# A change to a kernel

A Trainium2 kernel in raw Bass. Each change is traced through the code before it is run; then its result is given, and at the end why.

## The inputs

From the reference program:

~~~python
D_MODEL = 1024
BATCH = 1
SEQ = 512
DEPTH = 2
CHUNK = 64
EPS = 1e-6
HEAD_DIM = 64
A_HEADS = 8
A_KV_HEADS = 2
A_WINDOW = 128
A_WIN_CHUNKS = A_WINDOW // CHUNK
A_WIDTH = A_HEADS * HEAD_DIM
N_BUCKETS = 32
MAX_DISTANCE = 128
R_HEADS = 4
R_QK_DIM = 64
R_V_DIM = 128
R_WIDTH = R_HEADS * R_V_DIM
S_HEADS = 8
S_HEAD_DIM = 64
S_D_INNER = S_HEADS * S_HEAD_DIM
S_STATE = 64
S_GROUPS = 2
S_CONV = 4
S_XBC = S_D_INNER + 2 * S_GROUPS * S_STATE
D_MIX = A_WIDTH + R_WIDTH + S_D_INNER
IN_SPLITS = (A_HEADS * HEAD_DIM, A_KV_HEADS * HEAD_DIM, A_KV_HEADS * HEAD_DIM,
             R_HEADS * R_QK_DIM, R_HEADS * R_QK_DIM, R_WIDTH, R_WIDTH,
             S_D_INNER, S_XBC, S_HEADS)
D_IN = sum(IN_SPLITS)
FFN_DIM = 2816
FFN_CONV = 3
kernel_name = 'hybrid_swa_retention_ssd_convffn'
_drawn_inputs = setup_inputs
def setup_inputs(seed: int = 0) -> dict:
    key = jax.random.key(seed)
    ks = jax.random.split(key, 20)
    f32 = jnp.float32
    def nrm(k, shape, s):
        return jax.random.normal(k, shape, f32) * s
    x = nrm(ks[0], (BATCH, SEQ, D_MODEL), 1.0)
    w_in = nrm(ks[1], (DEPTH, D_MODEL, D_IN), D_MODEL ** -0.5)
    w_out = nrm(ks[2], (DEPTH, D_MIX, D_MODEL), D_MIX ** -0.5)
    norm_mix_g = 1.0 + nrm(ks[3], (DEPTH, D_MODEL), 0.02)
    norm_ffn_g = 1.0 + nrm(ks[4], (DEPTH, D_MODEL), 0.02)
    final_norm_g = 1.0 + nrm(ks[5], (D_MODEL,), 0.02)
    rel_bias = nrm(ks[6], (N_BUCKETS, A_HEADS), 0.5)
    attn_sinks = nrm(ks[7], (DEPTH, A_HEADS), 0.5)
    ret_gn_g = 1.0 + nrm(ks[8], (DEPTH, R_WIDTH), 0.02)
    ssm_conv_w = nrm(ks[9], (DEPTH, S_CONV, S_XBC), S_CONV ** -0.5)
    ssm_conv_b = nrm(ks[10], (DEPTH, S_XBC), 0.01)
    dt0 = jnp.exp(jax.random.uniform(ks[11], (DEPTH, S_HEADS), f32, math.log(1e-3), math.log(1e-1)))
    ssm_dt_bias = dt0 + jnp.log(-jnp.expm1(-dt0))
    ssm_A_log = jnp.log(jax.random.uniform(ks[12], (DEPTH, S_HEADS), f32, 1.0, 16.0))
    ssm_D = 1.0 + nrm(ks[13], (DEPTH, S_HEADS), 0.1)
    ssm_norm_g = 1.0 + nrm(ks[14], (DEPTH, S_D_INNER), 0.02)
    ffn_w_up = nrm(ks[15], (DEPTH, D_MODEL, 2 * FFN_DIM), D_MODEL ** -0.5)
    ffn_conv_w = nrm(ks[16], (DEPTH, FFN_CONV, FFN_DIM), FFN_CONV ** -0.5)
    ffn_conv_b = nrm(ks[17], (DEPTH, FFN_DIM), 0.01)
    ffn_w_down = nrm(ks[18], (DEPTH, FFN_DIM, D_MODEL), FFN_DIM ** -0.5)
    return {'x': x, 'w_in': w_in, 'w_out': w_out, 'norm_mix_g': norm_mix_g,
            'norm_ffn_g': norm_ffn_g, 'final_norm_g': final_norm_g, 'rel_bias': rel_bias,
            'attn_sinks': attn_sinks, 'ret_gn_g': ret_gn_g, 'ssm_conv_w': ssm_conv_w,
            'ssm_conv_b': ssm_conv_b, 'ssm_dt_bias': ssm_dt_bias, 'ssm_A_log': ssm_A_log,
            'ssm_D': ssm_D, 'ssm_norm_g': ssm_norm_g, 'ffn_w_up': ffn_w_up,
            'ffn_conv_w': ffn_conv_w, 'ffn_conv_b': ffn_conv_b, 'ffn_w_down': ffn_w_down}
def setup_inputs(seed=0):
    import zlib
    import numpy as np
    out = dict(_drawn_inputs(seed))
    spreads = {}
    factors = {'norm_ffn_g': 2.763,
     'final_norm_g': 19.777,
     'attn_sinks': 184.208,
     'ret_gn_g': 5.254,
     'ssm_conv_b': 5.392,
     'ssm_norm_g': 3.806,
     'ffn_conv_b': 8.0,
     'rel_bias': 2.868}
    for name, (base, spread) in spreads.items():
        noise = np.random.default_rng([zlib.crc32(name.encode()), seed]).standard_normal(out[name].shape)
        drawn = base * np.exp(spread * noise) if base else spread * noise
        out[name] = __import__('jax').numpy.asarray(drawn.astype(out[name].dtype))
    for name, factor in factors.items():
        out[name] = (out[name] * factor).astype(out[name].dtype)
    return out
~~~

## The kernel

This version passes the check below. Parts that the changes do not touch are left out, as marked.

~~~python
import math
import concourse.bass as bass
from concourse import mybir
from contextlib import ExitStack
DEPTH = 2
D, S, P = 1024, 512, 128
KD = D // P
FFN = 2816
FT = FFN // P
HALVES = ((0, 12), (12, 10))
BLK = 128
NB = S // BLK
CH = 64
NCH = S // CH
EPS = 1e-6
NEG = -1e30
TINY = 1e-30
SLOTS = 4
POOL_SQUARES = 2
FIRST_LOADS = "x0 w0 x1 x2 x3 w1 x4 x5 w2 x6 x7 w3".split()
U_CONV, U_K, U_V, U_Q, U_RK, U_RQ, U_RV = (0, 1, 2, 3, 5, 7), 4, 6, 8, 12, 14, 16
GROUP = 4
CONV_ORDER = (0, 1, 2, 5, 3, 7)
TOKEN_GROUPS = (U_RK, U_RV)
U_Z, U_RG = (20, 21, 22, 23), (24, 25, 26, 27)
N_IN = 28
U_OUT = N_IN
U_UP = [U_OUT + 24, 0]
U_DN = [U_UP[0] + 2 * HALVES[0][1], 0]
U_UP[1] = U_DN[0] + 8
U_DN[1] = U_UP[1] + 2 * HALVES[1][1]
N_UNITS = U_DN[1] + 8
N_EV = N_UNITS - 2
def unit_tiles():
    return [8] * N_IN + [4] * 24 + [8] * 24 + [12] * 8 + [8] * 20 + [10] * 8
# ... lines 36 to 59 left out
SEGS, UNIT_END, PACK_END, N_SEGS = segments()
N_PACKS = len(PACK_END)
SEG0 = 5
SCHEDULE = (
# ... lines 64 to 70 left out
def step_of(name):
    head = name.rstrip("0123456789")
    return head, int(name[len(head):]) if len(name) > len(head) else 0
BANKS = {
# ... lines 75 to 78 left out
def banks_of(name):
    if name == "FNORM":
        return BANKS["NORM"]
    return BANKS[name] if name in BANKS else BANKS.get(step_of(name)[0], ())
def bank_uses():
    count, number = [0] * 6, {}
    for name in SCHEDULE + ["FNORM"]:
        head, idx = step_of(name)
        banks = banks_of(name)
        for i, b in enumerate(banks):
            if idx == NB - 1 and (head, b) in (("SB", 1), ("RB", 5)):
                continue
            number[(name, i)] = count[b]
            count[b] += 1
    return number, count
BANK_USE, BANK_TOTAL = bank_uses()
ACT_LINKS = 5
DVE_LINKS = 86
KB = 256
OFF = {}
def lay(name, at, size):
    OFF[name] = (at, at + size)
    return at + size
# ... lines 102 to 120 left out
ARENA = _a
# ... lines 122 to 141 left out
def build(nc, a, out):
    f32, f32r = mybir.dt.float32, mybir.dt.float32r
    ALU, ACT, AX = mybir.AluOpType, mybir.ActivationFunctionType, mybir.AxisListType
    with ExitStack() as ctx:
        def sb(name, shape, dt=f32):
            return ctx.enter_context(nc.sbuf_tensor(name, shape, dt))
        def sem(name):
            return ctx.enter_context(nc.semaphore(name))
        x = sb("x", [P, KD, S])
        h_hi, h_lo = sb("h_hi", [P, KD, S], f32r), sb("h_lo", [P, KD, S], f32r)
        m_hi, m_lo = sb("m_hi", [P, 12, S], f32r), sb("m_lo", [P, 12, S], f32r)
        w_raw = sb("w_raw", [P, SLOTS, 512])
        w_hi, w_lo = sb("w_hi", [P, SLOTS, 512], f32r), sb("w_lo", [P, SLOTS, 512], f32r)
# ... lines 155 to 157 left out
        rstd, ssq = sb("rstd", [P, S]), sb("ssq", [P, S])
        sq = sb("sq", [P, 2, S])
# ... lines 160 to 163 left out
        c_all, p_all = sb("consts", [P, sum(CONSTS.values())]), sb("params", [P, sum(PARAMS.values())])
        consts, par = pieces(c_all, CONSTS), pieces(p_all, PARAMS)
        ident, ones = (consts[n] for n in ("ident", "ones"))
        dvec, sinks = (par[n].rearrange("p (l t) -> p l t", t=4) for n in ("D", "sinks"))
        dt_v, dt_e, dt_u, dt_w, dt_a = (sb(n, [P, 32]) for n in ("dt_v", "dt_e", "dt_u", "dt_w", "dt_a"))
        rstdc, vmean = sb("rstdc", [P, NB]), sb("vmean", [P, NB])
        exp_a = sb("exp_a", [P, 8])
        bias = sb("bias", [P, 4, P])
# ... lines 172 to 174 left out
        scratch = nc.dram_tensor("rel_scratch", (8, 64 * 192), f32, kind="Internal").ap()
        cum_rows = nc.dram_tensor("cum_rows", (8, S), f32, kind="Internal").ap()
        exp_rows = nc.dram_tensor("exp_rows", (8, S), f32, kind="Internal").ap()
        def ar(name, *dims):
            lo, hi = OFF[name]
            v = arena[:, lo:hi]
            if len(dims) == 1:
                return v.rearrange("p (a b) -> p a b", a=dims[0])
            if len(dims) == 2:
                return v.rearrange("p (a b c) -> p a b c", a=dims[0], b=dims[1])
            return v
# ... lines 186 to 202 left out
        relw, relh = ar("relh")[0:32, 0:8], ar("relh")[0:32, 8:]
        relt = ar("relt")[0:8, :]
        sq0 = arena[:, 4 * KB:4 * KB + KD * S].rearrange("p (o s) -> p o s", o=KD)
        yt = arena[:, 0:KD * S].rearrange("p (o s) -> p o s", o=KD)
        dense = [ctx.enter_context(nc.psum_tensor(f"dense{i}", [P, 512], f32)) for i in range(2)]
        M = [ctx.enter_context(nc.psum_tensor(f"mix{i}", [P, 512], f32)) for i in range(6)]
        raw_loaded = [sem(f"raw_loaded{i}") for i in range(SLOTS)]
        hi_ready, lo_ready = sem("w_hi_ready"), sem("w_lo_ready")
        run_done = sem("run_done")
        evac, group_evac = sem("unit_evacuated"), sem("group_unit_evacuated")
        m_ready = [sem(f"mix{i}_ready") for i in range(6)]
        m_free = [sem(f"mix{i}_free") for i in range(6)]
        x_loaded, c_loaded = [sem(f"x_loaded{o}") for o in range(KD)], sem("consts_loaded")
        p_loaded, rel_loaded = sem("params_loaded"), sem("rel_loaded")
# ... lines 217 to 219 left out
        h_hi_ready, h_lo_ready = sem("h_hi_ready"), sem("h_lo_ready")
        sq_ready, ssq_added, rstd_ready = sem("sq_ready"), sem("ssq_added"), sem("rstd_ready")
# ... lines 222 to 238 left out
        r_hi, r_lo = sem("ret_hi"), sem("ret_lo")
        f_scaled, f_conv, f_silu = sem("f_scaled"), sem("f_conv"), sem("f_silu")
        f_prod, f_hi, f_lo = sem("f_prod"), sem("f_hi"), sem("f_lo")
        relt_mm, relt_ready, rel_written = sem("relt_mm"), sem("relt_ready"), sem("rel_written")
        bias_loaded, setup_done = sem("bias_loaded"), sem("setup_done")
        y_ready, stored = sem("y_ready"), sem("stored")
        block = ctx.enter_context(nc.Block())
        def bank(b, parts):
            return M[b][:, :].rearrange("p (a c) -> p a c", a=parts)
        def ready(name, i, l):
            return l * BANK_TOTAL[banks_of(name)[i]] + BANK_USE[(name, i)] + 1
        @block.sync
        def _(sp):
            sp.dma_start(p_all[:, :], a["params"]).then_inc(p_loaded, 16)
            sp.dma_start(ar("relh")[0:32, :], a["rel"]).then_inc(rel_loaded, 16)
            for name in FIRST_LOADS:
                i = int(name[1:])
                if name[0] == "x":
                    sp.dma_start(x[:, i, :], a["xT"][i]).then_inc(x_loaded[i], 16)
                else:
                    sp.dma_start(w_raw[:, i, :], a["w"][i]).then_inc(raw_loaded[i], 16)
            sp.dma_start(wdt_raw[:, :], a["wdt"]).then_inc(wdt_loaded, 16)
            sp.dma_start(c_all[:, :], a["consts"]).then_inc(c_loaded, 16)
            def spread_bias():
                sp.wait_ge(relt_ready, 1)
                sp.dma_start(scratch.rearrange("h (q r) -> h q r", r=192)[:, :, 0:191],
                             relt.unsqueeze(1).broadcast_to([8, CH, 191])).then_inc(rel_written, 16)
            def biases():
                sp.wait_ge(rel_written, 16)
                for h in range(8):
                    t, hh = h // 2, h % 2
                    shear = scratch[h:h + 1, 63:63 + CH * 191].rearrange("o (q r) -> (o q) r", r=191)
                    sp.dma_start(bias[64 * hh:64 * hh + 64, t, :], shear[:, 0:P]).then_inc(bias_loaded, 16)
            for l in range(DEPTH):
                def weights(g0, g1):
                    with sp.Fori(g0, g1) as i:
                        for s in range(SLOTS):
                            sp.wait_ge(lo_ready, i * SLOTS + (l * N_PACKS + SLOTS + s + 1))
                            sp.dma_start(w_raw[:, s, :], a["w"][i * SLOTS + (l * N_PACKS + SLOTS + s)])\
                                .then_inc(raw_loaded[s], 16)
                def spread(n):
                    c = slice(BLK * n, BLK * n + BLK)
                    sp.dma_start(lms[:, n % 2].rearrange("p g j s -> p (g j) s"),
                                 cum_rows[:, c].unsqueeze(0).broadcast_to([P, 8, BLK])).then_inc(bc_loaded[n % 2], 16)
                    if n:
                        for g in range(2):
                            sp.dma_start(css[64 * g:64 * g + 64, n % 2],
                                         exp_rows[4 * g:4 * g + 4, c].unsqueeze(0).broadcast_to([64, 4, BLK]))\
                                .then_inc(ec_loaded[n % 2], 16)
                weights(0, 1)
                if l == 0:
                    spread_bias()
                weights(1, 2)
                if l == 0:
                    biases()
                weights(2, 5)
                sp.wait_ge(rows_done, l + 1)
                sp.wait_ge(m_free[5], ready("CM", 1, l) + 1)
                for i, rows in enumerate((cum_rows, exp_rows)):
                    for b in range(NB):
                        sp.dma_start(rows[:, BLK * b:BLK * b + BLK], crows[32 * b:32 * b + 8, i, :])\
                            .then_inc(cum_written, 16)
                sp.wait_ge(cum_written, (l + 1) * (16 * 2 * NB))
                spread(0)
                spread(1)
                weights(5, 7)
                sp.wait_ge(m_ready[4], ready("SB0", 1, l))
                sp.wait_ge(m_ready[5], ready("SB0", 2, l))
                spread(2)
                weights(7, 8)
                sp.wait_ge(m_ready[4], ready("SB1", 1, l))
                sp.wait_ge(m_ready[5], ready("SB1", 2, l))
                spread(3)
                weights(8, N_PACKS // SLOTS)
            for o in range(KD):
                sp.wait_ge(y_ready, o + 1)
                sp.dma_start(out[o], yt[:, o, :]).then_inc(stored, 16)
            sp.wait_ge(stored, 16 * KD)
        @block.gpsimd
        def _(pool):
            nc.gpsimd.memset(tok[:, :], 0.0).then_inc(lo_ready, SLOTS)
            def low(s, pack):
                pool.wait_ge(hi_ready, pack + 1)
                nc.gpsimd.tensor_tensor(w_lo[:, s, :], w_raw[:, s, :], w_hi[:, s, :].bitcast(f32),
                                        ALU.subtract).then_inc(lo_ready, 1)
            for o in range(POOL_SQUARES):
                pool.wait_ge(x_loaded[o], 16)
                nc.gpsimd.tensor_tensor(ssq[:, :] if o == 0 else sq[:, o % 2, :], x[:, o, :], x[:, o, :],
                                        ALU.mult).then_inc(pool_sq_ready, 1)
                low(o, o)
            for s in range(POOL_SQUARES, SLOTS):
                low(s, s)
            def lows(l, g0, g1):
                with pool.Fori(g0, g1) as i:
                    for s in range(SLOTS):
                        low(s, l * N_PACKS + s + i * SLOTS)
            nc.gpsimd.memset(wdt_g[:, :, :], 0.0).then_inc(wdt_zero, 1)
            pool.wait_ge(p_loaded, 16)
            pool.wait_ge(wdt_loaded, 16)
            pool.wait_ge(wdt_zero, 1)
            with pool.Fori(0, DEPTH) as l:
                nc.gpsimd.tensor_tensor(wdt_g[:, :, 0:8],
                                        wdt_raw[:, bass.ds(l * 64, 64)].rearrange("p (k h) -> p k h", h=8),
                                        par["g"][:, bass.ds(l * 2 * KD, KD)].unsqueeze(2).broadcast_to([P, KD, 8]),
                                        ALU.mult).then_inc(wdt_ready, 1)
                at = 1
                for n in range(2):
                    g = (SEGS[U_Z[2 * n + 1] + 2][-1][0] + 1) // SLOTS
                    lows(l, at, g)
                    at = g
                    pool.wait_ge(z_sq, l * 4 + 2 * n + 2)
                    nc.gpsimd.tensor_tensor(sq[:, 0, :], sq[:, 0, :], sq[:, 1, :], ALU.add).then_inc(z_sum, 1)
                lows(l, at, N_PACKS // SLOTS)
                with pool.If(l < DEPTH - 1):
                    for s in range(SLOTS):
                        low(s, l * N_PACKS + (N_PACKS + s))
        @block.scalar
        def _(act):
            links = [0]
            base = [0]
            def link(ins):
                links[0] += 1
                ins.then_inc(achain, 1)
                act.wait_ge(achain, base[0] + links[0])
            def high_tile(e, o):
                nc.scalar.activation(h_hi[:, o, :], x[:, o, :], ACT.Copy,
                                     scale=gcol(e, o)).then_inc(h_hi_ready, 1)
            def square_tile(e, o):
                if o >= 3:
                    act.wait_ge(ssq_added, e * 7 + o - 2)
                dst = ssq[:, :] if o == 0 else sq[:, o % 2, :]
                nc.scalar.activation(dst, x[:, o, :], ACT.Square).then_inc(sq_ready, 1)
            def norm_tile(e, o, l_evac):
                act.wait_ge(evac, l_evac)
                high_tile(e, o)
                square_tile(e, o)
            def rms(e, name, l):
                act.wait_ge(m_ready[1], ready(name, 0, l))
                nc.scalar.activation(rstd[:, :], M[1][:, :], ACT.Ln, scale=1.0 / D,
                                     bias=par["eps"][:, 0:1]).then_inc(m_free[1], 1)
                act.wait_ge(m_free[1], ready(name, 0, l) + 1)
                nc.scalar.activation(rstd[:, :], rstd[:, :], ACT.Exp, scale=-0.5).then_inc(rstd_ready, 1)
            def gcol(e, o):
                return par["g"][:, bass.ds(e * KD + o, 1)]
            nc.scalar.preload_act_table(ACT.Exp)
            act.wait_ge(p_loaded, 16)
            def first_square(o):
                if o >= KD - 2:
                    act.wait_ge(ssq_added, 1)
                dst = sq[:, o % 2, :] if o >= KD - 2 else sq0[:, o, :]
                nc.scalar.activation(dst, x[:, o, :], ACT.Square).then_inc(sq_ready, 1)
            for name in FIRST_LOADS:
                i = int(name[1:])
                if name[0] == "x":
                    act.wait_ge(x_loaded[i], 16)
                    high_tile(0, i)
                else:
                    act.wait_ge(raw_loaded[i], 16)
                    nc.scalar.activation(w_hi[:, i, :], w_raw[:, i, :], ACT.Copy).then_inc(hi_ready, 1)
                if i >= POOL_SQUARES and name[0] == "x":
                    first_square(i)
            act.wait_ge(c_loaded, 16 * N_CONST_LOADS)
            with act.Fori(0, DEPTH) as l:
                base[0] = l * ACT_LINKS
                links[0] = 0
                packs = [SLOTS]
                def hi_pack(slot, group, free):
                    act.wait_ge(raw_loaded[slot], (l * (N_PACKS // SLOTS) + group + 1) * 16)
                    act.wait_ge(run_done, l * N_SEGS + (SEG0 + free))
                    nc.scalar.activation(w_hi[:, slot, :], w_raw[:, slot, :], ACT.Copy).then_inc(hi_ready, 1)
                def hi_to(last):
                    while packs[0] <= last:
                        p = packs[0]
                        hi_pack(p % SLOTS, p // SLOTS, PACK_END[p - SLOTS])
                        packs[0] += 1
                def conv_silu(n):
                    t = U_CONV.index(n)
                    dst = bcT[:, t, :] if t < 2 else xs[:, t - 2, :]
                    act.wait_ge(conv_summed, l * 6 + CONV_ORDER.index(n) + 1)
                    nc.scalar.activation(dst, dst, ACT.Silu).then_inc(conv_done, 1)
                def split_from(dst, src, done):
                    nc.scalar.activation(dst, src, ACT.Copy).then_inc(done, 1)
                for name in SCHEDULE:
                    step, n = step_of(name)
                    if step == "NORM":
                        rms(0, name, l)
                    elif step == "G":
                        hi_to(SLOTS + n)
                    elif step in ("GQ", "GV"):
                        hi_to(2 * (U_RK if step == "GQ" else U_RV) + SLOTS + n)
                    elif step in ("LQ", "LV"):
                        if n == GROUP - 1:
# ... lines 431 to 435 left out
                    elif step == "D":
                        awaited = n in U_CONV + U_Z + U_RG or n >= U_OUT + 16
                        hi_to(SEGS[n][-1][0] + 2)
                        if awaited:
# ... lines 440 to 444 left out
                        elif n in U_Z:
                            t = U_Z.index(n)
                            act.wait_ge(evac, unit)
                            zt = pad[:, n % 2, 3:3 + S]
                            nc.scalar.activation(zt, zt, ACT.Silu).then_inc(z_silu, 1)
                        elif n in U_RG:
                            t = U_RG.index(n)
# ... lines 452 to 549 left out
                for half, (g0, ng) in enumerate(HALVES):
# ... lines 551 to 573 left out
                    for n in range(U_DN[half], U_DN[half] + 8):
                        hi_to(SEGS[n][-1][0] + 2)
                        if half == 1 and n < U_DN[1] + KD - 1:
                            norm_tile(l * 2 + 2, n - U_DN[1], l * N_EV + n + 1)
                act.wait_ge(evac, l * N_EV + (N_UNITS - 1) + 1)
                square_tile(l * 2 + 2, KD - 1)
                with act.If(l < DEPTH - 1):
# ... lines 581 to 585 left out
        def _(dve):
            V = nc.vector
            links = [0]
            base = [0]
            def link(ins):
                links[0] += 1
                ins.then_inc(dchain, 1)
                dve.wait_ge(dchain, base[0] + links[0])
            def gcol(e, o):
                return par["g"][:, bass.ds(e * KD + o, 1)]
            for i in range(6):
                V.memset(rstd[:, i:i + 1], 0.0).then_inc(m_free[i], 1)
            V.memset(rstd[:, 6:7], 0.0).then_inc(evac, 2)
            V.memset(rstd[:, 7:8], 0.0).then_inc(sq_ready, POOL_SQUARES)
            for i in range(2):
                link(V.memset(pad[:, i, 0:3], 0.0))
            dve.wait_ge(relt_mm, 1)
            V.tensor_copy(relt, dense[0][0:8, 0:191]).then_inc(relt_ready, 1)
            dve.wait_ge(p_loaded, 16)
            def low_tile(e, o):
                dve.wait_ge(h_hi_ready, e * 8 + o + 1)
                V.scalar_tensor_tensor(h_lo[:, o, :], x[:, o, :], gcol(e, o), h_hi[:, o, :].bitcast(f32),
                                       ALU.mult, ALU.subtract).then_inc(h_lo_ready, 1)
            def sum_tile(e, o):
                dve.wait_ge(sq_ready, e * 8 + o + 1)
                if o > 1:
                    dve.wait_ge(ssq_added, e * 7 + o - 1)
                V.tensor_tensor(ssq[:, :], ssq[:, :], sq[:, o % 2, :], ALU.add).then_inc(ssq_added, 1)
            def norm_tile(e, o):
                low_tile(e, o)
                if o:
                    sum_tile(e, o)
            def first_sum(o):
                if o < POOL_SQUARES:
                    dve.wait_ge(pool_sq_ready, o + 1)
                dve.wait_ge(sq_ready, o + 1)
                if o > 1:
                    dve.wait_ge(ssq_added, o - 1)
                src = sq[:, o % 2, :] if o < POOL_SQUARES else sq0[:, o, :]
                V.tensor_tensor(ssq[:, :], ssq[:, :], src, ALU.add).then_inc(ssq_added, 1)
            for o in range(KD):
                low_tile(0, o)
                if o > 2:
                    first_sum(o - 2)
            dve.wait_ge(c_loaded, 16 * N_CONST_LOADS)
            link(V.tensor_copy(ones_r[:, :], ones[:, :]))
            with dve.Fori(0, DEPTH) as l:
                base[0] = l * DVE_LINKS
                links[0] = 3
                for o in (KD - 2, KD - 1):
                    sum_tile(l * 2, o)
                def lo_from(dst, src, hi, done):
                    V.tensor_tensor(dst, src, hi.bitcast(f32), ALU.subtract).then_inc(done, 1)
                def conv(n):
                    t = U_CONV.index(n)
                    dst = bcT[:, t, :] if t < 2 else xs[:, t - 2, :]
                    taps = par["sconv"]
                    i = CONV_ORDER.index(n) % 2
                    link(V.tensor_scalar(dst, pad[:, i, 3:3 + S], taps[:, bass.ds(l * 30 + t * 5 + 3, 1)],
                                         taps[:, bass.ds(l * 30 + t * 5 + 4, 1)], ALU.mult, ALU.add))
                    for k in (2, 1, 0):
                        ins = V.scalar_tensor_tensor(
                            dst, pad[:, i, k:k + S], taps[:, bass.ds(l * 30 + t * 5 + k, 1)],
                            dst, ALU.mult, ALU.add)
                        if k:
                            link(ins)
                    ins.then_inc(conv_summed, 1)
                token_banks = (M[2], M[3], dense[0], dense[1])
                V.memset(ak[:, 0:CH], 0.0)
                V.memset(av[:, 0:CH], 0.0)
                for name in SCHEDULE:
                    step, n = step_of(name)
                    if step == "U":
                        if n == 0:
                            dve.wait_ge(rstd_ready, l * 2 + 1)
                        dve.wait_ge(run_done, l * N_SEGS + (SEG0 + UNIT_END[n]))
                        row = pad[:, CONV_ORDER.index(n) % 2, 3:3 + S]
                        if n < 2:
                            V.tensor_tensor(row, dense[n][:, :], rstd[:, :], ALU.mult).then_inc(evac, 1)
                            dve.wait_ge(evac, l * N_EV + n + 3)
                        else:
                            V.tensor_tensor(row, M[n][:, :], rstd[:, :], ALU.mult).then_inc(group_evac, 1)
                            dve.wait_ge(group_evac, l * 2 + n - 1)
                        conv(n)
                    elif step == "D":
                        dve.wait_ge(run_done, l * N_SEGS + (SEG0 + UNIT_END[n]))
                        d = dense[n % 2]
                        row = pad[:, n % 2, 3:3 + S]
# ... lines 674 to 684 left out
                        if n >= N_IN:
                            o = (n - N_IN) % 8
                            V.tensor_tensor(x[:, o, :], d[:, :], x[:, o, :], ALU.add).then_inc(evac, 1)
                            if n > N_IN + 16:
                                norm_tile(l * 2 + 1, o - 1)
# ... lines 690 to 742 left out
                            V.tensor_tensor(cbm[:, g], bank(2 + g, NB), consts["causal"][:, :].unsqueeze(1)
                                            .broadcast_to([P, NB, P]), ALU.mult).then_inc(m_free[2 + g], 1)
                    elif step == "SA":
                        def heads(t, at):
                            return t[:, at:at + 8].unsqueeze(2).broadcast_to([P, 8, 64])
# ... lines 748 to 841 left out
                            if c == 0:
                                dve.wait_ge(a_hi, l * 8 + 2 * n + 2)
                            V.tensor_tensor(m_lo[:, 4:8, at:at + CH], src,
                                            m_hi[:, 4:8, at:at + CH].bitcast(f32), ALU.subtract)\
                                .then_inc(m_free[av_bank] if c else a_lo, 1)
                    elif step == "QE":
                        if n:
                            dve.wait_ge(rot_done, l * 4 + n)
                        dve.wait_ge(run_done, l * N_SEGS + (SEG0 + UNIT_END[U_RK + n]))
                        src = token_banks[n][:, :].rearrange("p (h d) -> p h d", h=8)
                        dst = qk[:, n, :].rearrange("p (h d) -> p h d", h=8)
                        tmp = rot[:, :].rearrange("p (h d) -> p h d", h=8)
                        cos, sin = (consts[c].rearrange("p (b d) -> p b d", b=NB)[:, n, :].unsqueeze(1)
# ... lines 855 to 859 left out
                        V.scalar_tensor_tensor(tmp[:, :, 32:64], src[:, :, 0:32], rstdc[:, n:n + 1],
                                               sin[:, :, 32:64].broadcast_to([P, 8, 32]),
                                               ALU.mult, ALU.mult).then_inc(evac, 1)
                        dve.wait_ge(evac, l * N_EV + U_RK + n + 1)
                        V.tensor_tensor(qk[:, n, :], qk[:, n, :], rot[:, :], ALU.add).then_inc(rot_done, 1)
                    elif step == "VE":
                        if n:
                            dve.wait_ge(evac, l * N_EV + U_RV + n)
                        dve.wait_ge(run_done, l * N_SEGS + (SEG0 + UNIT_END[U_RV + n]))
                        src = token_banks[n][:, :].rearrange("p (h d) -> p h d", h=4)
                        link(V.tensor_reduce(vmean[:, :], src, AX.X, ALU.add))
                        link(V.tensor_scalar(vmean[:, :], vmean[:, :], rstdc[:, n:n + 1], 1.0 / P, ALU.mult, ALU.mult))
                        V.scalar_tensor_tensor(vtok[:, n], src, rstdc[:, n:n + 1],
                                               vmean[:, :].unsqueeze(2).broadcast_to([P, 4, P]),
                                               ALU.mult, ALU.subtract).then_inc(evac, 1)
                    elif step == "RA":
                        dec = consts["decin"][:, :].rearrange("p (t j s) -> p t j s", t=2, j=2)
# ... lines 877 to 917 left out
                for half, (g0, ng) in enumerate(HALVES):
                    k0 = links[0]
                    e0 = UNIT_END[U_UP[half] - 1]
                    with dve.Fori(0, ng) as i:
# ... lines 922 to 932 left out
                        V.scalar_tensor_tensor(fy, fpad[:, 0:S], par["fconv"][:, bass.ds(fi * 4, 1)],
                                               fy, ALU.mult, ALU.add).then_inc(f_conv, 1)
                        dve.wait_ge(run_done, l * N_SEGS + (SEG0 + e0 + 4) + i * 4)
                        V.tensor_tensor(fb, dense[1][:, :], rstd[:, :], ALU.mult).then_inc(evac, 1)
                        dve.wait_ge(evac, l * N_EV + (U_UP[half] + 2) + i * 2)
                        dve.wait_ge(f_silu, fi + 1)
                        V.tensor_tensor(fg, fs, fb, ALU.mult).then_inc(f_prod, 1)
                        dve.wait_ge(f_prod, fi + 1)
                        dve.wait_ge(f_hi, fi + 1)
                        V.tensor_tensor(m_lo[:, bass.ds(i, 1), :], fg.unsqueeze(1),
                                        m_hi[:, bass.ds(i, 1), :].bitcast(f32), ALU.subtract).then_inc(f_lo, 1)
                    links[0] = k0 + ng
                    for n in range(U_DN[half], U_DN[half] + 8):
                        o = n - U_DN[half]
                        dve.wait_ge(run_done, l * N_SEGS + (SEG0 + UNIT_END[n]))
                        V.tensor_tensor(x[:, o, :], dense[n % 2][:, :], x[:, o, :], ALU.add).then_inc(evac, 1)
                        if half == 1 and o:
                            low_tile(l * 2 + 2, o - 1)
                        if half == 1 and 1 < o < KD - 1:
                            sum_tile(l * 2 + 2, o - 1)
                with dve.If(l < DEPTH - 1):
                    low_tile(l * 2 + 2, KD - 1)
                assert links[0] == 3 + DVE_LINKS, links
            dve.wait_ge(rstd_ready, 2 * DEPTH + 1)
            for o in range(KD):
                V.scalar_tensor_tensor(yt[:, o, :], x[:, o, :], par["g"][:, 2 * DEPTH * KD + o:2 * DEPTH * KD + o + 1],
                                       rstd[:, :], ALU.mult, ALU.mult).then_inc(y_ready, 1)
        @block.tensor
        def _(pe):
            T = nc.tensor
            def mm(dst, lhsT, rhs, start=True, stop=True):
                return T.matmul(dst, lhsT, rhs, start=start, stop=stop)
            pe.wait_ge(rel_loaded, 16)
            mm(dense[0][0:8, 0:191], relw, relh).then_inc(relt_mm, 1)
            mm(dense[1][0:8, 0:8], relw, relw).then_inc(run_done, SEG0)
            pe.wait_ge(relt_ready, 1)
            def last_run(d, run, src_hi, src_lo, wait_for_tile):
                slot, pack, t0, k0, m = run
                pe.wait_ge(hi_ready, pack + 1)
                hi = [w_hi[:, slot, P * (t0 + j):P * (t0 + j) + P] for j in range(m)]
                lo = [w_lo[:, slot, P * (t0 + j):P * (t0 + j) + P] for j in range(m)]
                for j in range(m - 1):
                    wait_for_tile(k0 + j)
                    mm(d, hi[j], src_hi(k0 + j), start=k0 + j == 0, stop=False)
                    mm(d, hi[j], src_lo(k0 + j), start=False, stop=False)
                pe.wait_ge(lo_ready, pack + 1 + SLOTS)
                for j in range(m - 1):
                    mm(d, lo[j], src_hi(k0 + j), start=False, stop=False)
                wait_for_tile(k0 + m - 1)
                mm(d, hi[-1], src_hi(k0 + m - 1), start=False, stop=False)
                mm(d, lo[-1], src_hi(k0 + m - 1), start=False, stop=False)
                mm(d, hi[-1], src_lo(k0 + m - 1), start=False, stop=True).then_inc(run_done, 1)
            def unit(bankno, number, runs, src_hi, src_lo, wait_for_tile=None):
                pe.wait_ge(evac, number + 1)
                d = dense[bankno][:, :]
                last = runs[-1][3] + runs[-1][4] - 1
                for slot, pack, t0, k0, m in runs:
                    if wait_for_tile is not None and k0 + m - 1 == last and m > 1:
                        last_run(d, runs[-1], src_hi, src_lo, wait_for_tile)
                        continue
                    pe.wait_ge(hi_ready, pack + 1)
                    for j in range(m):
                        w = w_hi[:, slot, P * (t0 + j):P * (t0 + j) + P]
# ... lines 996 to 1005 left out
                    ins.then_inc(run_done, 1)
            def h_tile(event):
                def wait(k):
                    pe.wait_ge(h_hi_ready, event * 8 + k + 1)
                    pe.wait_ge(h_lo_ready, event * 8 + k + 1)
                return wait
            h_src = (lambda k: h_hi[:, k, :], lambda k: h_lo[:, k, :])
            def m_src(t0):
                return (lambda k: m_hi[:, t0 + k, :], lambda k: m_lo[:, t0 + k, :])
            def norm(e, name, l):
                pe.wait_ge(c_loaded, 16 * N_CONST_LOADS)
                pe.wait_ge(ssq_added, e * 7 + 7)
                take(name, 0, l)
                mm(M[1][:, :], ones[:, :], ssq[:, :]).then_inc(m_ready[1], 1)
            def take(name, i, l):
                pe.wait_ge(m_free[banks_of(name)[i]], ready(name, i, l))
            with pe.Fori(0, DEPTH) as l:
                def dense_unit(n, src, wait_for_tile=None):
                    runs = [(p % SLOTS, l * N_PACKS + p, t0, k0, m) for p, t0, k0, m in SEGS[n]]
                    unit(n % 2, l * N_EV + n - 2, runs, *src, wait_for_tile)
                token_banks = (M[2], M[3], dense[0], dense[1])
                group_banks = (dense[0], dense[1], M[2], M[3])
                def group_mm(u, k, low, start=False, stop=False):
                    w = (w_lo if low else w_hi)[:, k % SLOTS, P * u:P * u + P]
                    d = group_banks[u][:, :]
                    ins = mm(d, w, h_hi[:, k, :], start, stop)
                    return ins if low else mm(d, w, h_lo[:, k, :], False, False)
                def group_pack(k):
                    h_tile(l * 2)(k)
                    pe.wait_ge(hi_ready, l * N_PACKS + k + 1)
                    for u in range(GROUP):
                        if k == 0 and u < 2:
                            pe.wait_ge(evac, l * N_EV + u + 1)
                        elif k == 0:
                            pe.wait_ge(m_free[u], l * BANK_TOTAL[u] + 1)
                        group_mm(u, k, False, start=k == 0)
                    pe.wait_ge(lo_ready, l * N_PACKS + k + 1 + SLOTS)
                    for u in range(GROUP):
                        ins = group_mm(u, k, True)
                    ins.then_inc(run_done, 1)
                def group_high(u):
                    for k in range(SLOTS, KD):
                        h_tile(l * 2)(k)
                        pe.wait_ge(hi_ready, l * N_PACKS + k + 1)
                        group_mm(u, k, False)
                def group_low(u):
                    for k in range(SLOTS, KD):
                        pe.wait_ge(lo_ready, l * N_PACKS + k + 1 + SLOTS)
                        ins = group_mm(u, k, True, stop=k == KD - 1)
                    ins.then_inc(run_done, 1)
                def group_last(u):
                    for k in range(SLOTS, KD):
                        group_mm(u, k, False)
                        group_mm(u, k, True, stop=k == KD - 1).then_inc(run_done, 1)
                def token_mm(t, k, low, start=False, stop=False):
                    w = (w_lo if low else w_hi)[:, k % SLOTS, :]
                    c = slice(BLK * t, BLK * t + BLK)
                    d = token_banks[t][:, :]
                    ins = mm(d, h_hi[:, k, c], w, start, stop)
                    return ins if low else mm(d, h_lo[:, k, c], w, False, False)
                def token_pack(u, k):
                    pe.wait_ge(hi_ready, l * N_PACKS + 2 * u + k + 1)
                    for t in range(NB):
                        if k == 0 and u == U_RK and t < 2:
                            take("AT0", t, l)
                        elif k == 0:
                            pe.wait_ge(evac, l * N_EV + u + t + 1 - GROUP)
                        token_mm(t, k, False, start=k == 0)
                    pe.wait_ge(lo_ready, l * N_PACKS + 2 * u + k + 1 + SLOTS)
                    for t in range(NB):
                        ins = token_mm(t, k, True)
                    ins.then_inc(run_done, 1)
# ... lines 1078 to 1090 left out
                def ret_tile(k):
                    pe.wait_ge(r_lo, l * 4 + k + 1)
# ... lines 1093 to 1297 left out
                    def up(u, i):
                        runs = [(2 * u + s, l * N_PACKS + (p0 + 2 * u + s) + i * 4, 0, 4 * s, 4) for s in range(2)]
                        unit(u, l * N_EV + (U_UP[half] - 2 + u) + i * 2, runs, *h_src,
                             h_tile(l * 2 + 1) if half == 0 and u == 0 else None)
                    def g_tile(k):
                        if k in (0, ng - 1):
                            pe.wait_ge(f_lo, l * FT + (g0 + ng - 1 + (k > 0)))
# ... lines 1305 to 1315 left out
            take("NORM", 0, DEPTH)
            pe.wait_ge(ssq_added, DEPTH * 14 + KD - 3)
            mm(M[1][:, :], ones[:, :], ssq[:, :], True, False)
            for o in (KD - 2, KD - 1):
                pe.wait_ge(sq_ready, DEPTH * 16 + o + 1)
                ins = mm(M[1][:, :], ones[:, :], sq[:, o % 2, :], False, o == KD - 1)
            ins.then_inc(m_ready[1], 1)
CONSTS = {"ident": P, "ones": P, "sel": 8, "causal": P, "cos": 64 * NB, "sin": 64 * NB,
          "decin": 4 * P, "qdec": 2 * P, "kdec": 4, "gch": 2}
PARAMS = {"g": (2 * DEPTH + 1) * KD, "sconv": DEPTH * 30, "sng": DEPTH * 4, "gng": DEPTH * 4,
          "fconv": DEPTH * FT * 4, "D": DEPTH * 4, "sinks": DEPTH * 4, "dtb": DEPTH * 8, "alog": DEPTH * 8, "eps": 1}
N_CONST_LOADS = 1
def pieces(tile, widths):
    at, views = 0, {}
    for n, w in widths.items():
        views[n] = tile[:, at:at + w]
        at += w
    return views
def constants():
# ... lines 1335 to 1342 left out
    ang = np.tile(ang.astype(np.float64), (2, 1)).reshape(64, NB, P).transpose(2, 1, 0)
# ... lines 1344 to 1348 left out
    scale = 64 ** -0.5
# ... lines 1350 to 1359 left out
    rel = np.arange(-127, 64)
# ... lines 1361 to 1379 left out
    def unit(w, out_cols):
        tiles.extend(w[P * k:P * k + P][:, out_cols] for k in range(w.shape[0] // P))
# ... lines 1382 to 1400 left out
    tiles.extend(np.zeros((P, P), np.float32) for _ in range(4 * SLOTS))
    t = np.stack(tiles).reshape(-1, 4, P, P)
    return np.ascontiguousarray(t.transpose(0, 2, 1, 3)).reshape(-1, P, 512)
def lay_out(i):
    import numpy as np
    def arr(n):
        return np.asarray(i[n])
    def by_feature(v):
        return np.ascontiguousarray(v.reshape(v.shape[0], -1, P).transpose(2, 0, 1)).reshape(P, -1)
# ... lines 1410 to 1428 left out
    for n, v in (("dtb", "ssm_dt_bias"), ("alog", "ssm_A_log")):
        p[n] = np.tile(arr(v).reshape(1, -1), (P, 1))
# ... lines 1431 to 1433 left out
def kernel(**inputs):
# ... lines 1435 to 1440 left out
    a = {n: nc.dram_tensor("in_" + n, v.shape, f32, kind="ExternalInput").ap() for n, v in arrays.items()}
    out = nc.dram_tensor("out_y", (KD, P, S), f32, kind="ExternalOutput").ap()
# ... lines 1443 to 1447 left out
~~~

## The check

Each version is built for the chip and then run in the instruction-level simulator with its race detector on. The run must end, and the outputs must be finite and agree with the reference within bounds. A version can fail by a data race, a semaphore race, a deadlock, NaN or inf, wrong values, a read of memory that it has not written, or a refusal by the build. The simulator fills memory that was never written with NaN and refuses most reads of bytes that still belong to an earlier tile.

## Change 1, to the kernel above

~~~diff
--- before.py
+++ after.py
@@ -17,7 +17,8 @@
 TINY = 1e-30
 SLOTS = 4
 POOL_SQUARES = 2
-FIRST_LOADS = "x0 w0 x1 x2 x3 w1 x4 x5 w2 x6 x7 w3".split()
+FIRST_LOADS = "x0 w0 x1 w1 x2 x3 w2 x4 x5 w3 x6 x7".split()
+WARM = 6
 U_CONV, U_K, U_V, U_Q, U_RK, U_RQ, U_RV = (0, 1, 2, 3, 5, 7), 4, 6, 8, 12, 14, 16
 GROUP = 4
 CONV_ORDER = (0, 1, 2, 5, 3, 7)
@@ -242,6 +243,8 @@
         relt_mm, relt_ready, rel_written = sem("relt_mm"), sem("relt_ready"), sem("rel_written")
         bias_loaded, setup_done = sem("bias_loaded"), sem("setup_done")
         y_ready, stored = sem("y_ready"), sem("stored")
+        g_loaded, late_loaded, zeroed = sem("g_loaded"), sem("late_consts_loaded"), sem("zeroed")
+        root_ready = sem("root_ready")
         block = ctx.enter_context(nc.Block())
         def bank(b, parts):
             return M[b][:, :].rearrange("p (a c) -> p a c", a=parts)
@@ -249,16 +252,12 @@
             return l * BANK_TOTAL[banks_of(name)[i]] + BANK_USE[(name, i)] + 1
         @block.sync
         def _(sp):
-            sp.dma_start(p_all[:, :], a["params"]).then_inc(p_loaded, 16)
-            sp.dma_start(ar("relh")[0:32, :], a["rel"]).then_inc(rel_loaded, 16)
-            for name in FIRST_LOADS:
-                i = int(name[1:])
-                if name[0] == "x":
-                    sp.dma_start(x[:, i, :], a["xT"][i]).then_inc(x_loaded[i], 16)
-                else:
-                    sp.dma_start(w_raw[:, i, :], a["w"][i]).then_inc(raw_loaded[i], 16)
+            sp.dma_start(x[:, 0, :], a["xT"][0]).then_inc(x_loaded[0], 16)
+            sp.dma_start(p_all[:, 0:G_COLS], a["params"][:, 0:G_COLS]).then_inc(g_loaded, 16)
+            for i in range(1, KD):
+                sp.dma_start(x[:, i, :], a["xT"][i]).then_inc(x_loaded[i], 16)
             sp.dma_start(wdt_raw[:, :], a["wdt"]).then_inc(wdt_loaded, 16)
-            sp.dma_start(c_all[:, :], a["consts"]).then_inc(c_loaded, 16)
+            sp.dma_start(c_all[:, 0:EARLY], a["consts"][:, 0:EARLY]).then_inc(c_loaded, 16)
             def spread_bias():
                 sp.wait_ge(relt_ready, 1)
                 sp.dma_start(scratch.rearrange("h (q r) -> h q r", r=192)[:, :, 0:191],
@@ -287,6 +286,7 @@
                                 .then_inc(ec_loaded[n % 2], 16)
                 weights(0, 1)
                 if l == 0:
+                    sp.dma_start(c_all[:, EARLY:], a["consts"][:, EARLY:]).then_inc(late_loaded, 16)
                     spread_bias()
                 weights(1, 2)
                 if l == 0:
@@ -316,6 +316,7 @@
             sp.wait_ge(stored, 16 * KD)
         @block.gpsimd
         def _(pool):
+            nc.gpsimd.memset(m_hi[:, 0, :].bitcast(f32), 0.0).then_inc(zeroed, 1)
             nc.gpsimd.memset(tok[:, :], 0.0).then_inc(lo_ready, SLOTS)
             def low(s, pack):
                 pool.wait_ge(hi_ready, pack + 1)
@@ -333,7 +334,7 @@
                     for s in range(SLOTS):
                         low(s, l * N_PACKS + s + i * SLOTS)
             nc.gpsimd.memset(wdt_g[:, :, :], 0.0).then_inc(wdt_zero, 1)
-            pool.wait_ge(p_loaded, 16)
+            pool.wait_ge(g_loaded, 16)
             pool.wait_ge(wdt_loaded, 16)
             pool.wait_ge(wdt_zero, 1)
             with pool.Fori(0, DEPTH) as l:
@@ -380,8 +381,13 @@
                 nc.scalar.activation(rstd[:, :], rstd[:, :], ACT.Exp, scale=-0.5).then_inc(rstd_ready, 1)
             def gcol(e, o):
                 return par["g"][:, bass.ds(e * KD + o, 1)]
-            nc.scalar.preload_act_table(ACT.Exp)
-            act.wait_ge(p_loaded, 16)
+            act.dma_start(w_raw[:, 0, :], a["w"][0]).then_inc(raw_loaded[0], 16)
+            act.dma_start(ar("relh")[0:32, :], a["rel"]).then_inc(rel_loaded, 16)
+            for i in range(1, SLOTS):
+                act.dma_start(w_raw[:, i, :], a["w"][i]).then_inc(raw_loaded[i], 16)
+            act.dma_start(p_all[:, G_COLS:], a["params"][:, G_COLS:]).then_inc(p_loaded, 16)
+            nc.scalar.preload_act_table(ACT.Silu)
+            act.wait_ge(g_loaded, 16)
             def first_square(o):
                 if o >= KD - 2:
                     act.wait_ge(ssq_added, 1)
@@ -397,7 +403,7 @@
                     nc.scalar.activation(w_hi[:, i, :], w_raw[:, i, :], ACT.Copy).then_inc(hi_ready, 1)
                 if i >= POOL_SQUARES and name[0] == "x":
                     first_square(i)
-            act.wait_ge(c_loaded, 16 * N_CONST_LOADS)
+            act.wait_ge(p_loaded, 16)
             with act.Fori(0, DEPTH) as l:
                 base[0] = l * ACT_LINKS
                 links[0] = 0
@@ -421,7 +427,10 @@
                 for name in SCHEDULE:
                     step, n = step_of(name)
                     if step == "NORM":
-                        rms(0, name, l)
+                        act.wait_ge(m_ready[1], ready(name, 0, l))
+                        nc.scalar.activation(rstd[:, :], M[1][:, :], ACT.Sqrt, scale=1.0 / D,
+                                             bias=par["eps"][:, 0:1]).then_inc(m_free[1], 1)
+                        nc.scalar.preload_act_table(ACT.Silu)
                     elif step == "G":
                         hi_to(SLOTS + n)
                     elif step in ("GQ", "GV"):
@@ -593,15 +602,14 @@
                 dve.wait_ge(dchain, base[0] + links[0])
             def gcol(e, o):
                 return par["g"][:, bass.ds(e * KD + o, 1)]
-            for i in range(6):
+            for i in (1, 2, 3, 5):
                 V.memset(rstd[:, i:i + 1], 0.0).then_inc(m_free[i], 1)
+            V.memset(rstd[:, 8:9], 0.0).then_inc(run_done, SEG0)
             V.memset(rstd[:, 6:7], 0.0).then_inc(evac, 2)
             V.memset(rstd[:, 7:8], 0.0).then_inc(sq_ready, POOL_SQUARES)
             for i in range(2):
                 link(V.memset(pad[:, i, 0:3], 0.0))
-            dve.wait_ge(relt_mm, 1)
-            V.tensor_copy(relt, dense[0][0:8, 0:191]).then_inc(relt_ready, 1)
-            dve.wait_ge(p_loaded, 16)
+            dve.wait_ge(g_loaded, 16)
             def low_tile(e, o):
                 dve.wait_ge(h_hi_ready, e * 8 + o + 1)
                 V.scalar_tensor_tensor(h_lo[:, o, :], x[:, o, :], gcol(e, o), h_hi[:, o, :].bitcast(f32),
@@ -621,19 +629,28 @@
                 dve.wait_ge(sq_ready, o + 1)
                 if o > 1:
                     dve.wait_ge(ssq_added, o - 1)
-                src = sq[:, o % 2, :] if o < POOL_SQUARES else sq0[:, o, :]
-                V.tensor_tensor(ssq[:, :], ssq[:, :], src, ALU.add).then_inc(ssq_added, 1)
+                src = sq[:, o % 2, :] if o < POOL_SQUARES or o >= KD - 2 else sq0[:, o, :]
+                V.tensor_tensor(ssq[:, :] if o == KD - 1 else M[0][:, :],
+                                ssq[:, :] if o == 1 else M[0][:, :], src, ALU.add).then_inc(ssq_added, 1)
             for o in range(KD):
                 low_tile(0, o)
+                if o == 0:
+                    dve.wait_ge(relt_mm, 1)
+                    V.tensor_copy(relt, M[4][0:8, 0:191]).then_inc(relt_ready, 1)
+                    dve.wait_ge(relt_ready, 1)
+                    V.memset(rstd[:, 4:5], 0.0).then_inc(m_free[4], 1)
                 if o > 2:
                     first_sum(o - 2)
+            for o in (KD - 2, KD - 1):
+                first_sum(o)
+            dve.wait_ge(ssq_added, KD - 1)
+            V.memset(rstd[:, 0:1], 0.0).then_inc(m_free[0], 1)
             dve.wait_ge(c_loaded, 16 * N_CONST_LOADS)
             link(V.tensor_copy(ones_r[:, :], ones[:, :]))
+            dve.wait_ge(p_loaded, 16)
             with dve.Fori(0, DEPTH) as l:
                 base[0] = l * DVE_LINKS
                 links[0] = 3
-                for o in (KD - 2, KD - 1):
-                    sum_tile(l * 2, o)
                 def lo_from(dst, src, hi, done):
                     V.tensor_tensor(dst, src, hi.bitcast(f32), ALU.subtract).then_inc(done, 1)
                 def conv(n):
@@ -657,6 +674,8 @@
                     step, n = step_of(name)
                     if step == "U":
                         if n == 0:
+                            dve.wait_ge(m_free[1], ready("NORM", 0, l) + 1)
+                            V.reciprocal(rstd[:, :], rstd[:, :]).then_inc(rstd_ready, 1)
                             dve.wait_ge(rstd_ready, l * 2 + 1)
                         dve.wait_ge(run_done, l * N_SEGS + (SEG0 + UNIT_END[n]))
                         row = pad[:, CONV_ORDER.index(n) % 2, 3:3 + S]
@@ -845,6 +864,8 @@
                                             m_hi[:, 4:8, at:at + CH].bitcast(f32), ALU.subtract)\
                                 .then_inc(m_free[av_bank] if c else a_lo, 1)
                     elif step == "QE":
+                        if n == 0:
+                            dve.wait_ge(late_loaded, 16)
                         if n:
                             dve.wait_ge(rot_done, l * 4 + n)
                         dve.wait_ge(run_done, l * N_SEGS + (SEG0 + UNIT_END[U_RK + n]))
@@ -952,6 +973,8 @@
                             sum_tile(l * 2 + 2, o - 1)
                 with dve.If(l < DEPTH - 1):
                     low_tile(l * 2 + 2, KD - 1)
+                    for o in (KD - 2, KD - 1):
+                        sum_tile(l * 2 + 2, o)
                 assert links[0] == 3 + DVE_LINKS, links
             dve.wait_ge(rstd_ready, 2 * DEPTH + 1)
             for o in range(KD):
@@ -962,10 +985,11 @@
             T = nc.tensor
             def mm(dst, lhsT, rhs, start=True, stop=True):
                 return T.matmul(dst, lhsT, rhs, start=start, stop=stop)
+            pe.wait_ge(zeroed, 1)
+            for _ in range(WARM):
+                mm(M[5][:, :], m_hi[:, 0, 0:P], m_hi[:, 0, :])
             pe.wait_ge(rel_loaded, 16)
-            mm(dense[0][0:8, 0:191], relw, relh).then_inc(relt_mm, 1)
-            mm(dense[1][0:8, 0:8], relw, relw).then_inc(run_done, SEG0)
-            pe.wait_ge(relt_ready, 1)
+            mm(M[4][0:8, 0:191], relw, relh).then_inc(relt_mm, 1)
             def last_run(d, run, src_hi, src_lo, wait_for_tile):
                 slot, pack, t0, k0, m = run
                 pe.wait_ge(hi_ready, pack + 1)
@@ -1030,15 +1054,27 @@
                     d = group_banks[u][:, :]
                     ins = mm(d, w, h_hi[:, k, :], start, stop)
                     return ins if low else mm(d, w, h_lo[:, k, :], False, False)
+                def first_pack():
+                    pe.wait_ge(h_hi_ready, l * 16 + 1)
+                    pe.wait_ge(hi_ready, l * N_PACKS + 1)
+                    w = [w_hi[:, 0, P * u:P * u + P] for u in range(GROUP)]
+                    for u in range(GROUP):
+                        if u < 2:
+                            pe.wait_ge(evac, l * N_EV + u + 1)
+                        else:
+                            pe.wait_ge(m_free[u], l * BANK_TOTAL[u] + 1)
+                        mm(group_banks[u][:, :], w[u], h_hi[:, 0, :], True, False)
+                    pe.wait_ge(h_lo_ready, l * 16 + 1)
+                    for u in range(GROUP):
+                        mm(group_banks[u][:, :], w[u], h_lo[:, 0, :], False, False)
                 def group_pack(k):
-                    h_tile(l * 2)(k)
-                    pe.wait_ge(hi_ready, l * N_PACKS + k + 1)
-                    for u in range(GROUP):
-                        if k == 0 and u < 2:
-                            pe.wait_ge(evac, l * N_EV + u + 1)
-                        elif k == 0:
-                            pe.wait_ge(m_free[u], l * BANK_TOTAL[u] + 1)
-                        group_mm(u, k, False, start=k == 0)
+                    if k == 0:
+                        first_pack()
+                    else:
+                        h_tile(l * 2)(k)
+                        pe.wait_ge(hi_ready, l * N_PACKS + k + 1)
+                        for u in range(GROUP):
+                            group_mm(u, k, False)
                     pe.wait_ge(lo_ready, l * N_PACKS + k + 1 + SLOTS)
                     for u in range(GROUP):
                         ins = group_mm(u, k, True)
@@ -1325,6 +1361,8 @@
 PARAMS = {"g": (2 * DEPTH + 1) * KD, "sconv": DEPTH * 30, "sng": DEPTH * 4, "gng": DEPTH * 4,
           "fconv": DEPTH * FT * 4, "D": DEPTH * 4, "sinks": DEPTH * 4, "dtb": DEPTH * 8, "alog": DEPTH * 8, "eps": 1}
 N_CONST_LOADS = 1
+G_COLS = PARAMS["g"]
+EARLY = sum(CONSTS[n] for n in ("ident", "ones", "sel", "causal"))
 def pieces(tile, widths):
     at, views = 0, {}
     for n, w in widths.items():
~~~

### Trace

1. The diff, hunk by hunk.
- `FIRST_LOADS` is reordered and `WARM = 6` is new. New semaphores are `g_loaded`, `late_loaded`, `zeroed` and `root_ready`.
- SP: x0 goes first, then params columns 0:G_COLS, x1..x7, wdt, and consts 0:EARLY. Consts EARLY: follow after `weights(0, 1)`.
- Pool: memset of `m_hi[:, 0, :]` increments `zeroed`; the params wait becomes `g_loaded`.
- ACT: issues w0..w3, relh and the rest of params. It waits `g_loaded`, then `p_loaded` in place of `c_loaded`. NORM becomes Sqrt.
- DVE: the initial memsets cover `m_free` 1, 2, 3, 5. `run_done` receives SEG0 from a memset of `rstd[:, 8:9]`. relt is read from M[4]. The first sum of squares accumulates in M[0]. `m_free[4]` and `m_free[0]` are released late. A reciprocal is added in U0, a `late_loaded` wait in QE0, and sums 6 and 7 move to the end of the loop body.
- PE: six warm matmuls into M[5], relt into M[4], and `first_pack`.
- Constants: G_COLS and EARLY.

2. Column splits. `g` is the first PARAMS entry, so G_COLS = 5*8 = 40 covers all of it. Pool, `high_tile` and `low_tile` read only `g` before `p_loaded`. `eps` and `sconv` are read inside the loops, after `act.wait_ge(p_loaded, 16)` and `dve.wait_ge(p_loaded, 16)`. EARLY = 128+128+8+128 = 392. cos and sin are read in QE, after `dve.wait_ge(late_loaded, 16)`; decin in RA is read on the same engine. Late constants read by ACT or PE, if any, stand in omitted lines.

3. ACT no longer waits `c_loaded`. At NORM it waits `m_ready[1]`, and the PE's `norm` waits `c_loaded` first, so later ACT reads of early constants are covered.

4. Weight loads from two queues. Does SP's second increment of `raw_loaded[s]` mix with ACT's? SP waits lo_ready >= 4+s+1, which needs Pool's low of pack s. That needs hi_ready s+1, which ACT gives only after raw_loaded[s] >= 16. The full 16 has arrived before the second DMA is issued, which is the completion rule in the Trainium skill's "DMA: Bandwidth & Descriptors".

5. Startup deadlock? ACT issues every load before it waits. Pool's `zeroed` needs nothing. The PE runs the warm matmuls and relt once rel_loaded = 16. DVE finishes `low_tile(0, 0)` after ACT's first high tile, waits `relt_mm`, copies, and raises `m_free[4]`. ACT at x6 waits ssq_added >= 1. That comes from `first_sum(1)`, which needs h_hi_ready 4, pool_sq_ready 2 and sq_ready 2. x3 precedes x6 and Pool needs only x0, x1 and w0, so no cycle forms.

6. Warm matmuls: `m_hi[:, 0, :]` is zeroed before the read through `zeroed`. M[5] is written without a take, but only the PE has touched it, and its next user is again the PE, in order. relt in M[4] is read by DVE, then `relt_ready` is awaited, then `m_free[4]` reaches 1. Dense[0] and dense[1] no longer need the removed `relt_ready` wait.

7. `run_done`: 5 from DVE, then PE increments. The first PE increment follows `pe.wait_ge(evac, 1)`, and evac's 2 comes from the memset queued after the `run_done` one. Thresholds keep their old base.

8. Sums in M[0]. o=1: M[0] = ssq + sq[1]. o=2..5: M[0] += sq0[o]. o=6: M[0] += sq[0]. o=7: ssq = M[0] + sq[1]. Each has one PSUM input and fp32 output, as the Trainium skill's "PSUM — Partial Sum Buffer" allows. Each trip from o=2 waits ssq_added >= o-1, which closes the read after write. x7 overwrites sq[1] only after ssq_added >= 1. There are seven increments, so `norm` at e=0 sees 7. For l=0, sums 6 and 7 of event 2 run in the `If`, giving 14+7 = 21 before NORM of layer 1. At l=1 they are skipped, and the final PE code uses sq_ready itself and waits 28+5.

9. `first_pack`: h_hi_ready l*16+1 equals event 2l, tile 0. Each bank gets start=True on the hi product, then the h_lo product, then group_low. The order is sound.

10. NORM: ACT writes sqrt into rstd and increments m_free[1]. DVE waits ready+1, takes the reciprocal in place and increments rstd_ready, then waits l*2+1. The count stays two per layer, with the ffn one from `rms`. The order of DVE steps before U0 is in omitted lines.

11. The memsets used as carriers write columns of rstd. Is each ordered before ACT's `nc.scalar.activation(rstd[:, :], M[1][:, :], ACT.Sqrt` of layer 0? Columns 1, 2, 3, 5, 6, 7, 8 are first on the DVE queue. Column 4 comes before `first_sum(1)`. All of those precede the seventh ssq_added increment on a strict FIFO engine, and the PE awaits that increment before the matmul that raises m_ready[1].

12. Column 0 differs. `dve.wait_ge(ssq_added, KD - 1)` is followed by `V.memset(rstd[:, 0:1], 0.0).then_inc(m_free[0], 1)`. The seventh increment comes before this memset. The PE's `norm` waits c_loaded, ssq_added >= 7 and m_free[1] >= 1; m_free[1] was raised at the start. The matmul sets m_ready[1], and ACT then writes all of rstd, column 0 included. None of these waits needs the memset's completion. The only signal it gives is m_free[0], and the next DVE increment, dchain from `ones_r`, is not awaited by ACT in the printed lines.

13. Could another PE wait supply it? G packs use dense[0], dense[1], M[2] and M[3], awaiting evac, m_free[2] and m_free[3]. h_lo_ready 8 comes from `low_tile(0, 7)`, before the memset. A take of M[0] ahead of NORM would order the pair, and the BANKS and SCHEDULE lines are omitted. Releasing M[0] only at the end of the sums suits a bank not needed before NORM. Before the change, column 0 was cleared at the queue's head and had the order of step 11.

14. In time the small memset very likely lands long before the 512-column fp32 matmul and the Sqrt finish, so values would be right. As ordering, two engines write `rstd[:, 0:1]` with no semaphore between them. Were the memset late, token column 0 would lose its root.

15. Weighing: counts, banks and loads close. The one open pair is DVE's column 0 memset against ACT's Sqrt in layer 0, a write-write data race unless an omitted step takes M[0] before NORM. The forecast is a report from the race detector, with a pass left open by that omitted schedule.

Verdict before the run: it fails with a data race (chance of passing: 42 in 100).

### Result

The version failed with a data race.

~~~text
RaceCondition: Single-core race (core 0)
WRITE(rstd) without proper synchronization with prior op WRITE(rstd) which is DVE instruction #27, but this WRITE is only synchronized with DVE instructions through #26.
Prior Instruction I-2289 : DVE Memset wait:S[ssq_added]>=7 out=[dt.float32@rstd_set:[[512, 128], [1, 1]]] mode=Const constant=0  update:S[mix0_free]++1
Current Instruction I-752 : ACT Activation wait:S[mix1_ready]>=R[Activation_tmp_749] out=[dt.float32@rstd_set:[[512, 128], [1, 512]]] in=[dt.float32@mix1_set:[[512, 128], [1, 512]], dt.float32@params_set+340:[[341, 128], [1, 1]], 0.0009765625, 0] func=ActivationFunctionType.Sqrt  update:S[mix1_free]++1
~~~

## Trying a fix

Steps 12 to 15 found it: prior DVE #27 is the `rstd[:, 0:1]` memset, current is ACT's Sqrt, ordered only through #26, the seventh sum. A repair must put that memset before `m_ready[1]`; its own `m_free[0]` increment, awaited in `norm`, does so without moving any write.

~~~diff
--- before.py
+++ after.py
@@ -1040,4 +1040,5 @@
                 pe.wait_ge(c_loaded, 16 * N_CONST_LOADS)
                 pe.wait_ge(ssq_added, e * 7 + 7)
+                pe.wait_ge(m_free[0], 1)
                 take(name, 0, l)
                 mm(M[1][:, :], ones[:, :], ssq[:, :]).then_inc(m_ready[1], 1)
~~~

The matmul in `norm` then follows the memset's `m_free[0]` increment, and ACT's Sqrt follows that matmul through `m_ready[1]`. The memset needs no `norm`, so no cycle forms, and later norms find the count already reached. Later releases of M[0] likely follow takes that need the first one, so no semaphore race is expected. The main risk is a second fault in an omitted reader of `rstd` or of the late constants. Chance of passing: 80 in 100.

The patched version passed the check.

The run confirms the cause: with `pe.wait_ge(m_free[0], 1)` in `norm`, the check passes; it was not run on a chip. The wait cures the fault. It gives up only the freedom of layer 0's first `norm` to run before that memset, since later calls find the count reached. ACT could instead await `m_free[0]` before its Sqrt, so the try's "must put that memset before `m_ready[1]`" is too strict: as long as it writes `rstd`, the memset only has to be ordered before the Sqrt. The forecast's "likely" about later releases of M[0] is a guess at left-out lines.

## Why change 1 failed

On the DVE, whose queue is strict FIFO, a semaphore increment on a compute instruction orders what its own instruction and earlier ones on that queue wrote, not what the next one writes. Before the change the column 0 memset stood at the head of the DVE queue, ahead of every sum that `norm` awaits.

The code leaves the order unenforced on a chip too. If the memset landed between the Sqrt and `V.reciprocal`, column 0 would be the reciprocal of zero; that was not run.

The trace in hindsight. The forecast was right. Step 12 decided it with "None of these waits needs the memset's completion", and step 11 rightly cleared the other eight carrier columns. The result settles the doubt of step 13, which rested on the omitted BANKS and SCHEDULE lines: no take of M[0] orders the pair before the Sqrt. The patched version supplies a wait on M[0]'s release there. Step 14's "very likely lands long before" is a timing guess that no run tests. Step 8's "Each has one PSUM input" is false for o=1, which reads `ssq` and `sq[:, 1, :]`, both in SBUF; the rule allows at most one PSUM input, so its conclusion stands. Step 9 names `group_low` where the first pack's low-weight product is issued by `group_mm(u, k, True)` in `group_pack`; the order it finds still holds.

To carry over. When a write is moved later in its queue, even a dummy one that only carries a semaphore increment, check its target bytes again: an increment issued before it, even by the instruction just ahead, does not order it against another engine's read or write.
